# A change to a kernel

A Trainium2 kernel in raw Bass. Each change is traced through the code before it is run; then its result is given, and at the end why.

## The inputs

From the reference program:

~~~python
D_MODEL = 1024
BATCH = 1
SEQ = 256
DEPTH = 1
DEC_BATCH = 8
DEC_SEQ = 1
PAST_LEN = 1024
PAGE_SIZE = 128
GDN_HEADS = 8
GDN_DK = 64
GDN_DV = 64
GDN_CONV = 4
GDN_CHUNK = 64
GDN_QKV = 2 * GDN_HEADS * GDN_DK + GDN_HEADS * GDN_DV
DSA_HEADS = 8
DSA_KV_HEADS = 4
DSA_DH = 64
IDX_HEADS = 4
IDX_DIM = 64
TOPK_MAX = 256
Q_BLOCK = 128
MEM_LEN = 256
MEM_HEADS = 4
MEM_DH = 128
N_BRANCH = 3
BRANCH_W = 512
N_EXPERTS = 32
TOP_K = 4
D_FF = 1024
SWIGLU_LIMIT = 7.0
SWIGLU_ALPHA = 1.702
MOE_BLOCK = 128
EPS = 1e-6
SPLITS = (GDN_QKV, GDN_HEADS * GDN_DV, GDN_HEADS, GDN_HEADS,
          DSA_HEADS * DSA_DH, DSA_KV_HEADS * DSA_DH, DSA_KV_HEADS * DSA_DH,
          IDX_HEADS * IDX_DIM, IDX_DIM, IDX_HEADS,
          MEM_HEADS * MEM_DH, N_BRANCH * D_MODEL)
D_IN = sum(SPLITS)
kernel_name = "hybrid_gdn_dsa_mem_moe_step"
F32 = jnp.float32
gather_rows = jax.vmap(_rows)
~~~

The reference program's inputs, by name, type and shape:

~~~text
x_prompt: float32 [1, 256, 1024]
x_sample: float32 [8, 1, 1024]
cache_k: float32 [1, 80, 128, 4, 64]
cache_v: float32 [1, 80, 128, 4, 64]
cache_k_idx: float32 [1, 80, 128, 64]
cache_mem_k: float32 [1, 8, 256, 4, 128]
cache_mem_v: float32 [1, 8, 256, 4, 128]
state_gdn: float32 [1, 8, 8, 64, 64]
state_conv: float32 [1, 8, 3, 1536]
page_table: int32 [8, 8]
mem_prompt: float32 [1, 256, 1024]
norm_attn: float32 [1, 1024]
w_in: float32 [1, 1024, 6996]
conv_w: float32 [1, 4, 1536]
gdn_a_log: float32 [1, 8]
gdn_dt_bias: float32 [1, 8]
gdn_norm: float32 [1, 64]
norm_mem: float32 [1, 1024]
w_mem_kv: float32 [1, 1024, 1024]
w_branch: float32 [1, 3, 512, 1024]
w_out: float32 [1, 1024, 1024]
norm_ffn: float32 [1, 1024]
w_router: float32 [1, 1024, 32]
b_router: float32 [1, 32]
w_gate_up: float32 [1, 32, 1024, 2048]
b_gate_up: float32 [1, 32, 2048]
w_down: float32 [1, 32, 1024, 1024]
b_down: float32 [1, 32, 1024]
norm_final: float32 [1024]
~~~

## The kernel

This version passes the check below. Parts that the changes do not touch are left out, as marked.

~~~python
from contextlib import ExitStack
import concourse.bass as bass
from concourse import mybir
F32 = mybir.dt.float32
I32 = mybir.dt.int32
ALU = mybir.AluOpType
ACT = mybir.ActivationFunctionType
AX = mybir.AxisListType.X
P = 128
D = 1024
KD = D // P
NP, NS = 256, 8
NT = NP + NS
TOK = [(0, P), (P, P), (NP, NS)]
PAST, PAGE, NPAGES, NPOOL = 1024, 128, 8, 80
L = PAST + 1
NEG = -1e30
TAKEN = -3e38
EPS = 1e-6
NE, TOPK, FF = 32, 4, 1024
SLOTS = 64
HALF = FF // 2
# ... lines 23 to 25 left out
TOP_PROMPT, TOP_SAMPLE = 64, 256
MERGE_ORDER = (2, 1, 0)
MAX_PASSES = -(-NT // SLOTS)
# ... lines 29 to 40 left out
Z0 = OT0 + 12 * NT
# ... lines 42 to 45 left out
ORDERS = {
    "te_steps": [
        ("sv_ps", 1), ("xT_ps", 8), ("memT_ps", 8), ("sidx_scores", 1), ("iw_ps", 1), ("sc8_ps", 1),
        ("iscore_ps", 2), ("mkT_ps", 4), ("tok_ps", 3), ("PTm_ps", 1),
        ("smv_step", 8), ("smvT_ps", 1), ("s64_ps", 1), ("PT64_ps", 1), ("sv_step", 8), ("svT_ps", 1), ("cstate_ps", 1), ("crow_ps", 1),
# ... lines 51 to 67 stand in the diff
        ("conv_ready", 12), ("so_read", 3), ("crow_ready", 1), ("sconv_ready", 12), ("silu_ready", 12), ("dtx_ready", 1),
# ... lines 69 to 75 stand in the diff
SHARED = {}
# ... lines 77 to 81 left out
def program(nc, x_prompt, x_sample, cache_k, cache_v, cache_k_idx, cache_mem_k, cache_mem_v,
# ... lines 83 to 88 left out
    with ctx:
        A = ctx.enter_context(nc.sbuf_tensor("arena", [P, ARENA], F32))
# ... lines 91 to 93 left out
        def S(name):
            if name in SHARED:
                name = SHARED[name][0]
            if name not in sems:
                sems[name] = ctx.enter_context(nc.semaphore(name))
            return sems[name]
        def after(name, count):
            return S(name), SHARED[name][1] + count
        def area(at, *shape):
            n = 1
            for s in shape:
                n *= s
            v = A[:, at:at + n]
            if len(shape) == 2:
                v = v.rearrange("p (a b) -> p a b", a=shape[0])
            if len(shape) == 3:
                v = v.rearrange("p (a b c) -> p a b c", a=shape[0], b=shape[1])
            return v
        bank = [ctx.enter_context(nc.psum_tensor(f"bank{i}", [P, 512], F32)) for i in range(8)]
# ... lines 113 to 115 left out
        before = sb("before", P)
# ... lines 117 to 127 left out
        eps = sb("eps", 1)
        xc_i, ec_i, lv_i, slot_i = (area(KT0 + 128 + 64 * i, 64).bitcast(I32) for i in range(4))
        ptab = sb("ptab", 64, I32)
        svec = area(KT0, P)
        svT = sb("svT", 64)
        gnorm = sb("gnorm", 1)
        alog = sb("alog", 2)
        ssq = sb("ssq", 8)
        rinv = sb("rinv", 8)
        iwtok = sb("iwtok", 8)
        wmix = sb("wmix", 8)
        top8 = sb("top8", 8)
# ... lines 140 to 154 left out
        xraw = area(KV0, 3, 1024)
        memraw = area(KV0 + 3072, 2, 1024)
        sqs = area(KV0 + 5120, 1024)
        proj = area(PT0, NTILES, NT)
        hT = area(HT0, KD, NT)
# ... lines 160 to 182 left out
        sc8 = area(Z0 + 10504, L)
# ... lines 184 to 191 left out
        X = area(Z0 + 7168, 2, 512)
        XT = area(Z0 + 8192, 2, 512)
        T1 = area(Z0 + 9216, 2, 512)
        EG = area(Z0 + 10240, 4, NT)
# ... lines 196 to 201 stand in the diff
        nrm = area(PT0 + GQ * NT, 12, NT)
        sS = area(KV0, 8, 4, 64)
        ksr = area(KV0 + 2048, 512)
        Lm = area(KV0 + 2560, 2, 512)
# ... lines 206 to 214 left out
        mergedT = [area(at, NT) for at in merged_at]
        assert Z0 + 3 * NT <= Z0 + 1024 and KV0 + 5696 + NT <= KT0
        acc = area(Z0 + 2112, 3, 1024)
        sgate = area(KT0 + 896, 2, NT)
# ... lines 219 to 236 left out
        bdn = area(Z0 + 6400, 1024)
# ... lines 238 to 240 left out
        prob = area(PROB0, 3, NE + 1)
        sel = area(Z0 + 8928, 3, NE)
        slotcol = area(SCOL0, 3, NE + 1)
        probT = area(Z0 + 9120, NT)
        rt = area(Z0 + 9384, 4, NE)
        sqs2 = area(Z0 + 9512, 1024)
        npass = sb("npass", 4, I32)
        cntf = sb("cntf", 8)
        ring = area(0, CHUNKS, 2048)
# ... lines 250 to 262 left out
        def piece_view(name):
            i = index[name]
            w = pieces[i][2]
            if w is None:
                return slot[i % RING_SLOTS][:, 0:4096].rearrange("p (k n) -> p k n", k=4)
            return slot[i % RING_SLOTS][:, 0:KD * w].rearrange("p (k n) -> p k n", k=KD)
        def wait_piece(eng, name):
            i = index[name]
            eng.wait_ge(S(f"slot{i % RING_SLOTS}_loaded"), 16 * (i // RING_SLOTS + 1))
# ... lines 272 to 289 left out
        tiles += [("dq", 128 * i, 128, DQ) for i in range(4)]
        tiles += [("mq", 128 * i, 128, MQ + i) for i in range(4)]
# ... lines 292 to 297 left out
        n_proj = {}
# ... lines 299 to 301 left out
        heads_it = [("mem", a, h) for a in range(2) for h in range(4)] + \
# ... lines 303 to 305 left out
        def merge_banks(i):
            if i < 8:
# ... lines 308 to 321 stand in the diff
                    if old in n_proj:
                        sp.wait_ge(S("proj_done"), n_proj[old])
                    else:
                        first = old[0] == "g" and old[-1] == "0"
                        nth = MERGE_ORDER.index(int(old[1] if old[0] == "g" else old[2]))
                        sp.wait_ge(S("br_ps"), KD * nth + (4 if first else KD))
                done = S(f"slot{i % RING_SLOTS}_loaded")
                if name[0:2] == "br":
# ... lines 330 to 332 left out
                    else:
                        rows = src.rearrange("(t u j d) n -> u d t j n", t=2, u=2, j=2)
# ... lines 335 to 340 left out
            def load_gate_up(v, e):
                for j in range(KD):
                    sp.wait_ge(S("gu_free"), v * KD + (j + 1))
                    sp.dma_start(ring[:, j, :], w_gate_up[0, bass.DynSlice(e, 1), j * P:(j + 1) * P, :]
                                 .rearrange("o p n -> (o p) n")).then_inc(S(f"chunk{j}_loaded"), 16)
                sp.wait_ge(S("bias_ps"), v + 1)
                sp.dma_start(brow[0:1, :], b_gate_up[0, bass.DynSlice(e, 1)]).then_inc(S("brow_loaded"), 16)
            def load_down(v, e):
                for j in range(DN):
                    sp.wait_ge(S("dn_free"), v * DN + (j + 1))
                    r0 = j * 2 * P
                    sp.dma_start(ring[:, KD + j, :].rearrange("p (c n) -> p c n", c=2),
# ... lines 353 to 371 stand in the diff
            sp.dma_start(y_sample.rearrange("b o d -> (b o) d"), acc[0:NS, 2, :]).then_inc(S("out_written"), 16)
            sp.wait_ge(S("out_written"), 32)
        @block.gpsimd
        def _(pool):
            n = [0]
            def link(ins):
                n[0] += 1
# ... lines 379 to 387 stand in the diff
            pool.dma_start(alog[0:8, 1:2], gdn_dt_bias.rearrange("o v -> v o")).then_inc(S("small_loaded"), 16)
# ... lines 389 to 473 left out
            for hh in range(2):
                pool.dma_start(ssm_prompt[0, 0].rearrange("(h e) k v -> e k h v", e=2)[hh], St[hh * 64:hh * 64 + 64, :, :])\
                    .then_inc(S("pool_stored"), 16)
            pool.wait_ge(S("sS_ready"), 4)
            for hh in range(2):
                pool.dma_start(ssm_sample[0].rearrange("b (h e) k v -> e k (b h) v", e=2)[hh],
                               sS[hh * 64:hh * 64 + 64, :, :, :].rearrange("p b h v -> p (b h) v")).then_inc(S("pool_stored"), 16)
            pool.wait_ge(*after("og_ready", 4))
            pool.wait_ge(S("pool_stored"), 16 * 7)
# ... lines 483 to 488 stand in the diff
# ... lines 489 to 491 left out
        def _(act):
            n = [0]
            def link(ins):
                n[0] += 1
                ins.then_inc(S("act_done"), 1)
# ... lines 497 to 512 stand in the diff
            def evac(i):
# ... lines 514 to 521 left out
                elif nm == "dq":
                    kv = c // 128
                    t, u = kv // 2, kv % 2
                    link(act.activation(proj[u * 64:u * 64 + 64, DQ + 2 * t, :], b[0:64, 0:NT], ACT.Copy))
# ... lines 526 to 538 stand in the diff
# ... lines 539 to 596 left out
            for i in range(8, 11):
                gate_sigmoid(i)
            act.wait_ge(*after("sconv_ready", 12))
# ... lines 600 to 606 stand in the diff
            link(act.activation(dtx[0:8, :], dtx[0:8, :], ACT.Ln, bias=1.0))
# ... lines 608 to 620 left out
            for hp in range(4):
                act.wait_ge(*after("EG_ps", hp + 1))
                signal(act.activation(EG[:, hp, :], bank[4 + hp % 2][:, 0:NT], ACT.Exp), "EG_ready")
# ... lines 624 to 629 stand in the diff
                signal(act.activation(nrm[:, 4 + t, :], proj[:, GZ + t, :], ACT.Sigmoid), "osq_ready")
# ... lines 631 to 638 stand in the diff
                signal(act.activation(rinv[0:w, j:j + 1], ssq[0:w, j:j + 1], ACT.Sqrt, bias=eps[0:w, :], scale=1.0 / D), "root2_ready")
            for k in range(KD):
                act.wait_ge(*after("h2T_ps", k + 1))
                signal(act.activation(h2T[:, k, :], bank[k % 4][:, 0:NT], ACT.Copy), "h2T_ready")
# ... lines 643 to 648 stand in the diff
            def rows_out(g):
                act.wait_ge(S("xg_ps"), g + 1)
                act.activation(xgs, bank[0][:, :], ACT.Copy).then_inc(S("xgs_ready"), 1)
            def columns_out(g):
                act.wait_ge(S("xgT_ps"), g + 1)
                act.activation(xgT, bank[1][:, :].rearrange("p (a b) -> p a b", a=4), ACT.Copy).then_inc(S("xgT_ready"), 1)
# ... lines 655 to 685 left out
        def _(pe):
            def mm(out, lhsT, rhs, start=True, stop=True, **kw):
                return pe.matmul(out, lhsT, rhs, start=start, stop=stop, **kw)
# ... lines 689 to 702 stand in the diff
                    last = tr(bank[k][:, j * P:(j + 1) * P], memraw[:, j, k * P:(k + 1) * P], P)
                last.then_inc(S("memT_ps"), 1)
            pe.wait_ge(*after("memT_ready", KD))
            def project(i):
# ... lines 707 to 712 left out
                for k in range(KD):
                    if nm in ("mkw", "mvw"):
                        last = mm(bank[i % NPROJ][:, :], memT[:, k, c * P:(c + 1) * P], w[:, k, :], k == 0, k == KD - 1)
# ... lines 716 to 742 stand in the diff
            pe.wait_ge(S("consts_ready"), 1)
            pe.wait_ge(S("proj_evac"), n_proj["idx"])
# ... lines 745 to 772 left out
            for a in range(2):
                if a:
                    pe.wait_ge(S("iscore_read"), a)
                for i in range(4):
                    h0 = (i % 2) * 64
# ... lines 778 to 784 stand in the diff
                if h >= 2:
                    pe.wait_ge(*after("mkT_ready", h - 1))
# ... lines 787 to 1007 left out
            for l in range(6):
                for a in range(2):
                    pe.wait_ge(S("lvl_ready"), 2 * l + a + 1)
                    if l:
                        pe.wait_ge(S("XT_ready"), 2 * (l - 1) + a + 1)
                    else:
                        pe.wait_ge(*after("kv_tok", 8))
                    for h in range(8):
                        for nn in range(2):
                            o = slice(nn * 64, nn * 64 + 64)
# ... lines 1018 to 1030 stand in the diff
            for a in range(2):
                for h in range(8):
                    for nn in range(2):
                        o = slice(nn * 64, nn * 64 + 64)
                        hs = slice(h * 64, (h + 1) * 64)
# ... lines 1036 to 1039 left out
            for c in range(4):
# ... lines 1041 to 1049 left out
                for h in range(8):
# ... lines 1051 to 1056 stand in the diff
                    hs = slice(h * 64, (h + 1) * 64)
# ... lines 1058 to 1065 left out
            for b in range(NS):
                for h in range(8):
                    r = slice((h % 2) * 64, (h % 2) * 64 + 64)
# ... lines 1069 to 1084 stand in the diff
                    r = slice((h % 2) * 64, (h % 2) * 64 + 64)
                    last = mm(bank[2][r, (h // 2) * 8 + b:(h // 2) * 8 + b + 1], sS[r, b, h // 2, :],
# ... lines 1087 to 1092 stand in the diff
            pe.wait_ge(*after("og_ready", 4))
            for i in range(16, 24):
                merge(i)
            pe.wait_ge(S("merge_step"), 24)
            for hf in range(2):
                wait_piece(pe, f"wo{hf}")
# ... lines 1099 to 1111 left out
            pe.wait_ge(*after("h2T_ready", KD))
            pe.wait_ge(S("moe_small"), 16 * 4)
            for j, (c0, w) in enumerate(TOK):
# ... lines 1115 to 1120 stand in the diff
            mm(bank[6][:, NE:2 * NE], ones[:, :], sel[:, 0, :], False, True)
            mm(bank[6][0:NS, 2 * NE:3 * NE], before[0:NS, 0:NS], sel[0:NS, 2, :], True, False)
            mm(bank[6][0:NS, 2 * NE:3 * NE], ones[:, 0:NS], sel[:, 0, :], False, False)
            mm(bank[6][0:NS, 2 * NE:3 * NE], ones[:, 0:NS], sel[:, 1, :], False, True)
# ... lines 1125 to 1143 stand in the diff
            half_rows = (slice(0, SLOTS), slice(SLOTS, P))
# ... lines 1145 to 1195 left out
            def spread(v, j):
# ... lines 1197 to 1201 left out
                for hf in range(2):
# ... lines 1203 to 1209 stand in the diff
                with pe.Fori(0, NE - 1) as e:
# ... lines 1211 to 1226 left out
        def _(ve):
            n = [0]
            def link(ins):
                n[0] += 1
                ins.then_inc(S("ve_done"), 1)
                ve.wait_ge(S("ve_done"), n[0])
            def signal(ins, name):
                ins.then_inc(S(name), 1)
# ... lines 1235 to 1241 stand in the diff
                    signal(ve.tensor_tensor(at, g, product, ALU.mult), "merge_step")
# ... lines 1243 to 1256 stand in the diff
                signal(ve.tensor_scalar(hT[:, k, :], bank[k][:, 0:NT], svT[:, k:k + 1], None, ALU.mult), "hT_ready")
            for k in range(KD):
                ve.wait_ge(*after("memT_ps", k + 1))
                signal(ve.tensor_scalar(memT[:, k, :], bank[k][:, 0:NP], svT[:, 8 + k:9 + k], None, ALU.mult), "memT_ready")
# ... lines 1261 to 1277 left out
                    signal(ve.tensor_copy(dst, proj[s0:s0 + 64, IQ + i // 2, NP:NT]), "Qdi_ready")
# ... lines 1279 to 1310 left out
            def take_eight(rounds):
                for r in range(rounds):
                    link(ve.max(top8[0:8, :], sc8[0:8, :]))
                    link(ve.match_replace(sc8[0:8, :], top8[0:8, :], sc8[0:8, :], TAKEN))
# ... lines 1315 to 1363 left out
            for i in range(len(heads_it)):
# ... lines 1365 to 1374 left out
                if i == SM_IT + 2:
                    ve.wait_ge(S("sm_exp"), 1)
# ... lines 1377 to 1382 stand in the diff
                at = Z0 + 4096 + c * 512
                ins = ve.tensor_copy(A[:, at:at + 8 * 68].rearrange("p (b x) -> p b x", x=68)[:, :, 0:4],
                                     bank[0][:, c * 32:(c + 1) * 32].rearrange("p (b h) -> p b h", h=4))
                if c:
# ... lines 1387 to 1393 stand in the diff
                link(ve.tensor_copy(oT[:, 8 + h, NP:NT], bank[6][:, h * 33:h * 33 + 29:4]))
# ... lines 1395 to 1454 left out
            for t in range(12):
# ... lines 1456 to 1462 stand in the diff
            link(ve.tensor_scalar(proj[0:8, AA, :], proj[0:8, AA, :], 0.0, None, ALU.max))
# ... lines 1464 to 1529 left out
            for l in range(6):
                for a in range(2):
                    if l:
# ... lines 1533 to 1546 stand in the diff
# ... lines 1547 to 1595 left out
                signal(ve.tensor_tensor(sS[:, :, hp, :], sS[:, :, hp, :], bank[6 + hp % 2][:, :].rearrange("p (b v) -> p b v", b=8), ALU.add), "sS_ready")
# ... lines 1597 to 1621 left out
            for j, (c0, w) in enumerate(TOK):
# ... lines 1623 to 1634 left out
# ... lines 1635 to 1641 stand in the diff
                signal(ve.tensor_scalar(prob[0:w, j, 0:NE], prob[0:w, j, 0:NE], cntf[0:w, 7:8], None, ALU.mult), "prob_ready")
            ve.wait_ge(*after("rank_ps", 1))
# ... lines 1644 to 1648 left out
            for m in range(1, MAX_PASSES):
# ... lines 1650 to 1665 stand in the diff
# ... lines 1666 to 1668 left out
            ve.sem_inc(S("yx_ready"), 1)
            ve.sem_inc(S("y_added"), 1)
# ... lines 1671 to 1674 left out
            def choice(e):
                for j, w in tiles_of:
                    nj = j.stop - j.start
                    ve.tensor_tensor(Sg[0:w, j, :], iota_slot[0:w, 0:SLOTS].unsqueeze(1).to_broadcast([w, nj, SLOTS]),
                                     bc(column(SCOL0, j, w, e).unsqueeze(2), w, nj, SLOTS), ALU.is_equal).then_inc(S("Sg_step"), 1)
            def choice_ready(g):
                ve.wait_ge(S("Sg_step"), g * 2 + 2)
                ve.sem_inc(S("Sg_ready"), 1)
# ... lines 1683 to 1698 left out
            def activation(v):
                ve.wait_ge(S("gu_free"), v * KD + 2 * KD)
                ve.tensor_scalar(gate, bank[2][:, :], LIMIT, None, ALU.min).then_inc(S("gate_clipped"), 1)
                ve.tensor_scalar(up, bank[3][:, :], LIMIT, -LIMIT, ALU.min, ALU.max).then_inc(S("up_clipped"), 1)
                ve.wait_ge(S("up_clipped"), v + 1)
                ve.wait_ge(S("moe_sig"), v + 1)
                ve.scalar_tensor_tensor(out=gate, in0=up, scalar=1.0, in1=gate, op0=ALU.add, op1=ALU.mult)\
                    .then_inc(S("gated"), 1)
                ve.wait_ge(S("gated"), v + 1)
                ve.tensor_tensor(gate, gate, sig, ALU.mult).then_inc(S("act_ready"), 1)
            def add_outputs(v):
                for j, (c0, w) in enumerate(TOK):
                    for hf in range(2):
# ... lines 1712 to 1721 stand in the diff
                activation(v0)
                with ve.Fori(0, NE - 1) as e:
# ... lines 1724 to 1726 left out
                    ve.wait_ge(S("xg_ps"), g + 2)
# ... lines 1728 to 1736 left out
# ... lines 1737 to 1742 stand in the diff
            ve.sem_inc(S("acc_final"), 1)
            ve.wait_ge(S("gfin_loaded"), 16)
            for j, (c0, w) in enumerate(TOK):
                ve.wait_ge(*after("root3_ready", j + 1))
# ... lines 1747 to 1772 left out
~~~

## The check

Each version is built for the chip and then run in the instruction-level simulator with its race detector on. The run must end, and the outputs must be finite and agree with the reference within bounds. A version can fail by a data race, a semaphore race, a deadlock, NaN or inf, wrong values, a read of memory that it has not written, or a refusal by the build. The simulator fills memory that was never written with NaN and refuses most reads of bytes that still belong to an earlier tile.

## Change 1, to the kernel above

~~~diff
--- before.py
+++ after.py
@@ -51,17 +51,18 @@
         ("qksum_ps", 8), ("bg_ps", 1), ("G_ps", 1), ("GT_ps", 1), ("EG_ps", 4), ("BEs_ps", 1),
         ("row_ps", 4), ("kk_ps", 2), ("kvtok_ps", 2), ("ksr_ps", 1), ("uw_ps", 2), ("kS_ps", 1),
         ("vnr_ps", 1), ("outer_ps", 4), ("so_ps", 1), ("osum_ps", 4), ("h2T_ps", 8),
-        ("logit_ps", 3), ("rank_ps", 1), ("probT_ps", 1), ("bd_ps", 6),
+        ("logit_ps", 3), ("probT0_ps", 1), ("bd0_ps", 2), ("probT1_ps", 1), ("bd1_ps", 2), ("rank_ps", 1), ("probT2_ps", 1),
+        ("bd2_ps", 2),
     ],
     "act_steps": [
-        ("root_ready", 1), ("relu32_ready", 3), ("mkT_ready", 4), ("tok_ready", 3),
+        ("root_ready", 2), ("relu32_ready", 3), ("mkT_ready", 4), ("tok_ready", 3),
         ("smk_ready", 16), ("sk_ready", 32), ("smv_out", 1), ("sa_exp", 1), ("sv_out", 8), ("csig_ready", 12),
         ("softplus_ready", 1), ("qksq_ready", 8), ("qkroot_ready", 8), ("eG_ready", 1),
         ("EG_ready", 4), ("gam_ready", 2), ("osq_ready", 4), ("oroot_ready", 4), ("root2_ready", 3),
-        ("h2T_ready", 8), ("pexp_ready", 3), ("root3_ready", 3),
+        ("h2T_ready", 8), ("root3_ready", 3),
     ],
     "ve_steps": [
-        ("sv_ready", 1), ("x_normed", 5), ("hT_ready", 8), ("memT_ready", 8), ("Qdi_ready", 8),
+        ("x_normed", 3), ("sv_ready", 1), ("mem_normed", 2), ("hT_ready", 8), ("memT_ready", 8), ("Qdi_ready", 8),
         ("kiT_ready", 8), ("wmix_ready", 1), ("iwtok_ready", 1), ("sc8_read", 3),
         ("ibias_ready", 2), ("Qm_ready", 1), ("QdT_ready", 1), ("sm_nmax", 1),
         ("sm_p", 1), ("PTm_ready", 1), ("bias8_ready", 1), ("sa_nmax", 1), ("sa_p", 1), ("PT64_ready", 2),
@@ -69,7 +70,7 @@
         ("gT_ready", 1), ("qk_ready", 8), ("bg_ready", 2), ("G_ready", 1), ("GL_ready", 1),
         ("GT_ready", 1), ("BEs_ready", 1), ("kk_read", 2), ("kv_tok", 8), ("uw_ready", 4), ("qg_ready", 4),
         ("state0", 1), ("o_read", 1), ("vnT_ready", 1), ("go_ready", 4), ("og_ready", 4), ("x1_ready", 6),
-        ("h2_ready", 3), ("passes_known", 1), ("probT_ready", 1), ("bd_added", 6), ("acc_final", 1),
+        ("h2_ready", 3), ("passes_known", 1), ("bd_added", 6), ("acc_final", 1),
         ("y_ready", 3),
     ],
 }
@@ -196,6 +197,7 @@
         St = area(Z0 + 11296, 4, 64)
         vn = area(Z0 + 11552, 512)
         usol = gamT
+        gate0 = area(Z0 + 7168, KD, NT)
         dtx = area(Z0 + 7168, NT)
         dtn = area(Z0 + 7168 + NT, NT)
         wT = area(Z0 + 5120, 4, 256)
@@ -308,14 +310,19 @@
                 return bank[i % 2], bank[6 + i % 2]
             if 12 <= i < 16:
                 return bank[4 + i % 2], bank[6 + i % 2]
+            if i >= 16:
+                return bank[7 if i < 20 else i % 2], bank[2 + i % 2]
             return bank[i % 2], bank[2 + i % 2]
-        EARLY_ROUNDS = 20
+        EARLY_ROUNDS = 12
         SM_IT = 8
         @block.sync
         def _(sp):
+            sp.dma_start(svec[0:8, :], norm_attn.rearrange("o (r c) -> (o r) c", c=P)).then_inc(S("svec_loaded"), 16)
+            sp.dma_start(svec[8:16, :], norm_mem.rearrange("o (r c) -> (o r) c", c=P)).then_inc(S("svec_loaded"), 16)
+            sp.dma_start(svec[16:64, :], conv_w[0].rearrange("i (r c) -> (i r) c", c=P)).then_inc(S("svec_loaded"), 16)
             sp.dma_start(xraw[:, 0:2, :], x_prompt[0].rearrange("(a p) d -> p a d", p=P)).then_inc(S("x_loaded"), 16)
             sp.dma_start(xraw[0:NS, 2, :], x_sample.rearrange("b o d -> (b o) d")).then_inc(S("x_loaded"), 16)
-            sp.dma_start(memraw, mem_prompt[0].rearrange("(a p) d -> p a d", p=P)).then_inc(S("x_loaded"), 16)
+            sp.dma_start(memraw, mem_prompt[0].rearrange("(a p) d -> p a d", p=P)).then_inc(S("mem_loaded"), 16)
             for i, (name, src, w) in enumerate(pieces):
                 if i >= RING_SLOTS:
                     old = pieces[i - RING_SLOTS][0]
@@ -353,19 +360,24 @@
                                  w_down[0, bass.DynSlice(e, 1), r0:r0 + 2 * P, :]
                                  .rearrange("o (c p) n -> p (o c) n", p=P)).then_inc(S(f"chunk{KD + j}_loaded"), 16)
             sp.wait_ge(S("x1_ps"), 6)
+            sp.wait_ge(S("pool_stored"), 16 * 7)
             sp.sem_inc(S("gu_free"), KD)
             sp.sem_inc(S("dn_free"), DN)
             sp.sem_inc(S("bias_ps"), 1)
-            sp.wait_ge(*after("passes_known", 1))
-            passes = sp.value_load(npass[0:1, 0:1], min_val=1, max_val=MAX_PASSES)
+            passes = sp.alloc_register("sp_passes")
+            sp.reg_mov(passes, 1)
             with sp.Fori(0, passes) as q:
                 v0 = sp.snap(q * NE)
                 load_gate_up(v0, 0)
-                with sp.Fori(0, NE - 1) as e:
+                load_down(v0, 0)
+                sp.wait_ge(*after("passes_known", 1))
+                sp.reg_load(passes, npass[0:1, 0:1])
+                load_gate_up(v0 + 1, 1)
+                with sp.Fori(0, NE - 2) as e:
                     v = sp.snap(q * NE + e)
-                    e1 = sp.snap(e + 1)
-                    load_gate_up(v + 1, e1)
-                    load_down(v, e)
+                    e1, e2 = sp.snap(e + 1), sp.snap(e + 2)
+                    load_gate_up(v + 2, e2)
+                    load_down(v + 1, e1)
                 load_down(v0 + (NE - 1), NE - 1)
             sp.wait_ge(*after("y_ready", 3))
             sp.dma_start(y_prompt[0].rearrange("(a p) d -> p a d", p=P), acc[:, 0:2, :]).then_inc(S("out_written"), 16)
@@ -379,9 +391,6 @@
                 ins.then_inc(S("pool_done"), 1)
                 pool.wait_ge(S("pool_done"), n[0])
             pool.dma_start(ptab[0:1, :], page_table.rearrange("(o b) n -> o (b n)", o=1)).then_inc(S("ptab_loaded"), 16)
-            pool.dma_start(svec[0:8, :], norm_attn.rearrange("o (r c) -> (o r) c", c=P)).then_inc(S("small_loaded"), 16)
-            pool.dma_start(svec[8:16, :], norm_mem.rearrange("o (r c) -> (o r) c", c=P)).then_inc(S("small_loaded"), 16)
-            pool.dma_start(svec[16:64, :], conv_w[0].rearrange("i (r c) -> (i r) c", c=P)).then_inc(S("small_loaded"), 16)
             pool.dma_start(gnorm[0:64, :], gdn_norm.rearrange("o v -> v o")).then_inc(S("small_loaded"), 16)
             pool.dma_start(gnorm[64:128, :], gdn_norm.rearrange("o v -> v o")).then_inc(S("small_loaded"), 16)
             pool.dma_start(alog[0:8, 0:1], gdn_a_log.rearrange("o v -> v o")).then_inc(S("small_loaded"), 16)
@@ -483,6 +492,7 @@
             pool.dma_start(acc[:, 0:2, :], x_prompt[0].rearrange("(a p) d -> p a d", p=P)).then_inc(S("xagain_loaded"), 16)
             pool.dma_start(acc[0:NS, 2, :], x_sample.rearrange("b o d -> (b o) d")).then_inc(S("xagain_loaded"), 16)
             pool.dma_start(gffn, norm_ffn[0].partition_broadcast(P)).then_inc(S("moe_small"), 16)
+            pool.wait_ge(S("merge_step"), 24)
             pool.dma_start(brt, b_router[0].partition_broadcast(P)).then_inc(S("moe_small"), 16)
             pool.dma_start(wr, w_router[0].rearrange("(k p) n -> p k n", p=P)).then_inc(S("moe_small"), 16)
             pool.dma_start(bdn[0:NE, :], b_down[0]).then_inc(S("moe_small"), 16)
@@ -497,16 +507,24 @@
                 act.wait_ge(S("act_done"), n[0])
             def signal(ins, name):
                 ins.then_inc(S(name), 1)
-            act.wait_ge(S("x_loaded"), 48)
+            act.wait_ge(S("x_loaded"), 32)
             act.wait_ge(S("ident_ready"), 1)
-            for j, (t, m) in enumerate([(xraw[:, 0, :], P), (xraw[:, 1, :], P), (xraw[:, 2, :], NS),
-                                        (memraw[:, 0, :], P), (memraw[:, 1, :], P)]):
-                link(act.activation(sqs[0:m, :], t[0:m, :], ACT.Square, accum_out=ssq[0:m, j:j + 1]))
-            for j, m in enumerate([P, P, NS, P, P]):
-                link(act.activation(rinv[0:m, j:j + 1], ssq[0:m, j:j + 1], ACT.Sqrt, bias=eps[0:m, :], scale=1.0 / D))
-            act.sem_inc(S("root_ready"), 1)
+            rows = [(xraw[:, 0, :], P), (xraw[:, 1, :], P), (xraw[:, 2, :], NS), (memraw[:, 0, :], P), (memraw[:, 1, :], P)]
+            for first, last in ((0, 3), (3, 5)):
+                if first:
+                    act.wait_ge(S("mem_loaded"), 16)
+                for j in range(first, last):
+                    t, m = rows[j]
+                    link(act.activation(sqs[0:m, :], t[0:m, :], ACT.Square, accum_out=ssq[0:m, j:j + 1]))
+                for j in range(first, last):
+                    m = rows[j][1]
+                    link(act.activation(rinv[0:m, j:j + 1], ssq[0:m, j:j + 1], ACT.Sqrt, bias=eps[0:m, :], scale=1.0 / D))
+                act.sem_inc(S("root_ready"), 1)
             def gate_sigmoid(i):
                 act.wait_ge(S("gate_ps"), i + 1)
+                if i >= 16:
+                    signal(act.activation(gate0[:, i - 16, :], merge_banks(i)[0][:, 0:NT], ACT.Sigmoid), "sgate_ready")
+                    return
                 if i >= 2:
                     act.wait_ge(S("merge_step"), i - 1)
                 signal(act.activation(sgate[:, i % 2, :], merge_banks(i)[0][:, 0:NT], ACT.Sigmoid), "sgate_ready")
@@ -526,13 +544,13 @@
                     signal(act.activation(proj[u * 64:u * 64 + 64, DQ + 2 * t + 1, :], b[64:128, 0:NT], ACT.Copy), "proj_evac")
                 else:
                     signal(act.activation(proj[0:m, dst, :], b[0:m, 0:NT], ACT.Copy), "proj_evac")
-            for i in range(n_proj["dq"]):
+            for i in range(n_proj["mq"]):
                 evac(i)
             act.wait_ge(*after("sidx_scores", 1))
             act.activation(relu32[0:32, 0:512], bank[6][0:32, :], ACT.Relu).then_inc(S("relu32_ready"), 1)
             act.activation(relu32[0:32, 512:1024], bank[7][0:32, :], ACT.Relu).then_inc(S("relu32_ready"), 1)
             act.activation(relu32[0:32, 1024:1025], bank[3][0:32, 0:1], ACT.Relu).then_inc(S("relu32_ready"), 1)
-            for i in range(n_proj["dq"], n_proj["k"]):
+            for i in range(n_proj["mq"], n_proj["k"]):
                 evac(i)
             act.wait_ge(S("proj_evac"), n_proj["mvw"])
             act.dma_start(memk_prompt[0, 0].rearrange("(a p) h d -> p a (h d)", p=P), mk).then_inc(S("act_stored"), 16)
@@ -600,7 +618,7 @@
             for t in range(12):
                 signal(act.activation(nrm[:, t, :], conv[:, t, :], ACT.Sigmoid), "csig_ready")
             gate_sigmoid(11)
-            act.wait_ge(S("small_loaded"), 112)
+            act.wait_ge(S("small_loaded"), 64)
             link(act.activation(proj[0:8, BE, :], proj[0:8, BE, :], ACT.Sigmoid))
             act.wait_ge(*after("dtx_ready", 1))
             link(act.activation(dtx[0:8, :], dtx[0:8, :], ACT.Exp, scale=-1.0))
@@ -624,6 +642,8 @@
             for a in range(2):
                 act.wait_ge(S("gdiff_ready"), a + 1)
                 signal(act.activation(gamT[:, a, :], gamT[:, a, :], ACT.Exp), "gam_ready")
+            for i in range(16, 24):
+                gate_sigmoid(i)
             for t in range(4):
                 act.wait_ge(*after("go_ready", t + 1))
                 link(act.activation(nrm[:, 8 + t, :], oT[:, t, :], ACT.Square))
@@ -631,8 +651,6 @@
             for t in range(4):
                 act.wait_ge(*after("osum_ps", t + 1))
                 signal(act.activation(nrm[:, 8 + t, :], bank[t][:, 0:NT], ACT.Sqrt, bias=eps[:, :], scale=1.0 / 64), "oroot_ready")
-            for i in range(16, 24):
-                gate_sigmoid(i)
             for j, (c0, w) in enumerate(TOK):
                 act.wait_ge(*after("x1_ready", 2 * (j + 1)))
                 link(act.activation(sqs2[0:w, :], acc[0:w, j, :], ACT.Square, accum_out=ssq[0:w, j:j + 1]))
@@ -643,6 +661,8 @@
             for j, (c0, w) in enumerate(TOK):
                 act.wait_ge(S("lmax_ready"), j + 1)
                 signal(act.activation(prob[0:w, j, 0:NE], logit[0:w, j, :], ACT.Exp, bias=cntf[0:w, j:j + 1]), "pexp_ready")
+                act.wait_ge(*after(f"probT{j}_ps", 1))
+                signal(act.activation(probT[0:NE, c0:c0 + w], bank[7][0:NE, c0:c0 + w], ACT.Copy), "probT_ready")
             act.wait_ge(*after("passes_known", 1))
             passes = act.value_load(npass[0:1, 0:1], min_val=1, max_val=MAX_PASSES)
             act.sem_inc(S("xgT_ready"), 1)
@@ -689,14 +709,15 @@
             def tr(out, in_, m):
                 return pe.transpose(out, in_, ident[0:m, 0:m])
             pe.wait_ge(S("ident_ready"), 1)
-            pe.wait_ge(S("small_loaded"), 112)
+            pe.wait_ge(S("svec_loaded"), 48)
             tr(bank[7][:, 0:64], svec[0:64, :], 64).then_inc(S("sv_ps"), 1)
-            pe.wait_ge(*after("x_normed", 5))
+            pe.wait_ge(*after("x_normed", 3))
             pe.wait_ge(*after("sv_ready", 1))
             for k in range(KD):
                 for j, (c0, w) in enumerate(TOK):
                     last = tr(bank[k][:, c0:c0 + w], xraw[0:w, j, k * P:(k + 1) * P], w)
                 last.then_inc(S("xT_ps"), 1)
+            pe.wait_ge(*after("mem_normed", 2))
             for k in range(KD):
                 pe.wait_ge(*after("hT_ready", k + 1))
                 for j in range(2):
@@ -716,27 +737,32 @@
                     else:
                         last = mm(bank[i % NPROJ][0:m, 0:NT], w[:, k, c:c + m], hT[:, k, :], k == 0, k == KD - 1)
                 last.then_inc(S("proj_done"), 1)
+            def merge_gate(i):
+                nb, d = MERGE_ORDER[i // KD], i % KD
+                if d % 4 == 0:
+                    wait_piece(pe, f"g{nb}{d // 4}")
+                wg = piece_view(f"g{nb}{d // 4}")
+                if i >= 2:
+                    pe.wait_ge(S("sgate_ready"), i if 16 < i < 20 else i - 1)
+                for k in range(KD):
+                    last = mm(merge_banks(i)[0][:, 0:NT], wg[:, k, (d % 4) * P:(d % 4 + 1) * P], hT[:, k, :], k == 0, k == KD - 1)
+                last.then_inc(S("gate_ps"), 1)
             def merge(i):
                 nb, d = MERGE_ORDER[i // KD], i % KD
+                if nb != MERGE_ORDER[2]:
+                    merge_gate(i)
                 if d == 0:
                     wait_piece(pe, f"br{nb}")
                     if nb == 1:
                         pe.wait_ge(S("br1_part"), 48)
-                if d % 4 == 0:
-                    wait_piece(pe, f"g{nb}{d // 4}")
-                wb, wg = piece_view(f"br{nb}"), piece_view(f"g{nb}{d // 4}")
-                gate_bank, br_bank = merge_banks(i)
-                if i >= 2:
-                    pe.wait_ge(S("sgate_ready"), i - 1)
-                for k in range(KD):
-                    last = mm(gate_bank[:, 0:NT], wg[:, k, (d % 4) * P:(d % 4 + 1) * P], hT[:, k, :], k == 0, k == KD - 1)
-                last.then_inc(S("gate_ps"), 1)
+                wb = piece_view(f"br{nb}")
+                br_bank = merge_banks(i)[1]
                 if i >= 2:
                     pe.wait_ge(S("merge_step"), i - 1)
                 for c in range(4):
                     last = mm(br_bank[:, 0:NT], wb[:, c, d * P:(d + 1) * P], oT[:, 4 * nb + c, :], c == 0, c == 3)
                 last.then_inc(S("br_ps"), 1)
-            for i in range(n_proj["dq"]):
+            for i in range(n_proj["mq"]):
                 project(i)
             pe.wait_ge(*after("Qdi_ready", 8))
             pe.wait_ge(S("idx_loaded"), 16 * 64)
@@ -778,7 +804,7 @@
                     last = mm(bank[4 + i % 2][:, (i // 2) * 256:(i // 2) * 256 + 256],
                               proj[h0:h0 + 64, IQ + i // 2, a * P:(a + 1) * P], proj[h0:h0 + 64, IK, 0:NP])
                 last.then_inc(S("iscore_ps"), 1)
-            for i in range(n_proj["dq"], n_proj["k"]):
+            for i in range(n_proj["mq"], n_proj["k"]):
                 project(i)
             pe.wait_ge(S("proj_evac"), n_proj["k"])
             for h in range(4):
@@ -1018,13 +1044,16 @@
                             hs = slice(h * 64, (h + 1) * 64)
                             last = mm(bank[4 + a][o, hs], Lm[o, a, hs], X[o, a, hs])
                     last.then_inc(S("T1_ps"), 1)
+                if l == 0:
+                    continue
                 for a in range(2):
-                    pe.wait_ge(S("T1_ready"), 2 * l + a + 1)
+                    pe.wait_ge(S("T1_ready"), 2 * (l - 1) + a + 1)
                     for h in range(8):
                         for nn in range(2):
                             o = slice(nn * 64, nn * 64 + 64)
                             hs = slice(h * 64, (h + 1) * 64)
-                            mm(bank[0 + a][o, hs], XT[o, a, hs], T1[o, a, hs])
+                            if l < 5:
+                                mm(bank[0 + a][o, hs], XT[o, a, hs], T1[o, a, hs])
                             last = mm(bank[2 + a][o, hs], T1[o, a, hs], XT[o, a, hs])
                     last.then_inc(S("T2_ps"), 1)
             pe.wait_ge(S("XT_ready"), 12)
@@ -1051,6 +1080,7 @@
                     r = slice((h % 2) * 64, (h % 2) * 64 + 64)
                     last = mm(bank[4 + h % 2][o, (h // 2) * 64:(h // 2) * 64 + 64], wT[r, h // 2, cs], St[r, h // 2, :])
                 last.then_inc(S("wS_ps"), 1)
+                merge_gate(16 + c)
                 pe.wait_ge(S("vn_ready"), 2 * c + 2)
                 for h in range(8):
                     r = slice((h % 2) * 64, (h % 2) * 64 + 64)
@@ -1069,16 +1099,20 @@
                     last = mm(bank[2][r, (h // 2) * 8 + b:(h // 2) * 8 + b + 1], sS[r, b, h // 2, :],
                               conv[r, 4 + h // 2, NP + b:NP + b + 1])
             last.then_inc(S("kS_ps"), 1)
+            merge_gate(20)
             pe.wait_ge(*after("vnT_ready", 1))
             for t in range(4):
                 last = tr(bank[3][0:8, t * P:(t + 1) * P], vnT[:, t, :], P)
             last.then_inc(S("vnr_ps"), 1)
+            merge_gate(21)
             for hp in range(4):
                 pe.wait_ge(S("vnx_ready"), hp + 1)
                 for hh in range(2):
                     h = 2 * hp + hh
                     last = mm(bank[6 + hp % 2][hh * 64:hh * 64 + 64, :], ksr[0:8, h * 64:(h + 1) * 64], vnx[0:8, hh, :])
                 last.then_inc(S("outer_ps"), 1)
+                if hp < 2:
+                    merge_gate(22 + hp)
                 pe.wait_ge(S("sS_ready"), hp + 1)
             for b in range(NS):
                 for h in range(8):
@@ -1087,6 +1121,7 @@
                               conv[r, h // 2, NP + b:NP + b + 1])
             last.then_inc(S("so_ps"), 1)
             pe.wait_ge(*after("go_ready", 4))
+            pe.wait_ge(S("sgate_ready"), 24)
             for t in range(4):
                 pe.wait_ge(*after("osq_ready", t + 1))
                 mm(bank[t][:, 0:NT], blockones[:, :], nrm[:, 8 + t, :]).then_inc(S("osum_ps"), 1)
@@ -1115,6 +1150,15 @@
                 for k in range(KD):
                     last = mm(bank[4][0:w, j * NE:(j + 1) * NE], h2T[:, k, c0:c0 + w], wr[:, k, :], k == 0, k == KD - 1)
                 last.then_inc(S("logit_ps"), 1)
+            def down_biases(j, ps, out_banks):
+                c0, w = TOK[j]
+                pe.wait_ge(S("prob_ready"), j + 1)
+                tr(bank[7][0:NE, c0:c0 + w], prob[0:w, j, 0:NE], w).then_inc(S(ps[0]), 1)
+                pe.wait_ge(S("probT_ready"), j + 1)
+                for hf in range(2):
+                    mm(out_banks[hf][0:w, :], probT[0:NE, c0:c0 + w], bdn[0:NE, hf * 512:(hf + 1) * 512]).then_inc(S(ps[1]), 1)
+            down_biases(0, ("probT0_ps", "bd0_ps"), (bank[0], bank[1]))
+            down_biases(1, ("probT1_ps", "bd1_ps"), (bank[2], bank[3]))
             pe.wait_ge(S("sel_ready"), 3)
             mm(bank[6][:, 0:NE], before[:, :], sel[:, 0, :])
             mm(bank[6][:, NE:2 * NE], before[:, :], sel[:, 1, :], True, False)
@@ -1125,19 +1169,7 @@
             mm(bank[6][0:1, 3 * NE:4 * NE], ones[:, 0:1], sel[:, 0, :], True, False)
             mm(bank[6][0:1, 3 * NE:4 * NE], ones[:, 0:1], sel[:, 1, :], False, False)
             mm(bank[6][0:1, 3 * NE:4 * NE], ones[0:NS, 0:1], sel[0:NS, 2, :], False, True).then_inc(S("rank_ps"), 1)
-            pe.wait_ge(S("prob_ready"), 3)
-            for j, (c0, w) in enumerate(TOK):
-                last = tr(bank[7][0:NE, c0:c0 + w], prob[0:w, j, 0:NE], w)
-            last.then_inc(S("probT_ps"), 1)
-            pe.wait_ge(*after("probT_ready", 1))
-            i = 0
-            for j, (c0, w) in enumerate(TOK):
-                for hf in range(2):
-                    if i >= 2:
-                        pe.wait_ge(*after("bd_added", i - 1))
-                    mm(bank[i % 2][0:w, :], probT[0:NE, c0:c0 + w], bdn[0:NE, hf * 512:(hf + 1) * 512]).then_inc(S("bd_ps"), 1)
-                    i += 1
-            pe.wait_ge(*after("bd_added", 6))
+            down_biases(2, ("probT2_ps", "bd2_ps"), (bank[5], bank[4]))
             pe.wait_ge(*after("passes_known", 1))
             passes = pe.value_load(npass[0:1, 0:1], min_val=1, max_val=MAX_PASSES)
             pe.sem_inc(S("SwT_ps"), 1)
@@ -1203,7 +1235,9 @@
                     mm(bank[6 + hf][:, :], SwT[half_rows[hf], c0:c0 + P], yx[half_rows[hf], :]).then_inc(S("add_ps"), 1)
             with pe.Fori(0, passes) as q:
                 v0, g0 = pe.snap(q * NE), pe.snap(q * (NE + 1))
+                pe.wait_ge(*after("bd_added", 1))
                 gather(g0)
+                pe.wait_ge(*after("bd_added", 6))
                 transpose_tokens(g0)
                 gate_up(v0, g0, {6: lambda: gather(g0 + 1)})
                 transpose_tokens(g0 + 1)
@@ -1235,7 +1269,8 @@
             def bc(ap, *shape):
                 return ap.to_broadcast(list(shape))
             def merge(i):
-                at, product, g = mergedT[i % KD], merge_banks(i)[1][:, 0:NT], sgate[:, i % 2, :]
+                at, product = mergedT[i % KD], merge_banks(i)[1][:, 0:NT]
+                g = gate0[:, i - 16, :] if i >= 16 else sgate[:, i % 2, :]
                 ve.wait_ge(S("sgate_ready"), i + 1)
                 ve.wait_ge(S("br_ps"), i + 1)
                 if i < KD:
@@ -1243,14 +1278,18 @@
                 else:
                     link(ve.tensor_tensor(g, g, product, ALU.mult))
                     signal(ve.tensor_tensor(at, at, g, ALU.add), "merge_step")
-            ve.wait_ge(*after("sv_ps", 1))
-            signal(ve.tensor_copy(svT[:, :], bank[7][:, 0:64]), "sv_ready")
-            ve.wait_ge(*after("root_ready", 1))
-            for j, m in enumerate([P, P, NS, P, P]):
-                link(ve.reciprocal(rinv[0:m, j:j + 1], rinv[0:m, j:j + 1]))
-            for j, (t, m) in enumerate([(xraw[:, 0, :], P), (xraw[:, 1, :], P), (xraw[:, 2, :], NS),
-                                        (memraw[:, 0, :], P), (memraw[:, 1, :], P)]):
-                signal(ve.tensor_scalar(t[0:m, :], t[0:m, :], rinv[0:m, j:j + 1], None, ALU.mult), "x_normed")
+            rows = [(xraw[:, 0, :], P), (xraw[:, 1, :], P), (xraw[:, 2, :], NS), (memraw[:, 0, :], P), (memraw[:, 1, :], P)]
+            for first, last, name in ((0, 3, "x_normed"), (3, 5, "mem_normed")):
+                ve.wait_ge(*after("root_ready", 1 if first == 0 else 2))
+                for j in range(first, last):
+                    m = rows[j][1]
+                    link(ve.reciprocal(rinv[0:m, j:j + 1], rinv[0:m, j:j + 1]))
+                for j in range(first, last):
+                    t, m = rows[j]
+                    signal(ve.tensor_scalar(t[0:m, :], t[0:m, :], rinv[0:m, j:j + 1], None, ALU.mult), name)
+                if first == 0:
+                    ve.wait_ge(*after("sv_ps", 1))
+                    signal(ve.tensor_copy(svT[:, :], bank[7][:, 0:64]), "sv_ready")
             ve.wait_ge(*after("sv_ready", 1))
             for k in range(KD):
                 ve.wait_ge(*after("xT_ps", k + 1))
@@ -1377,6 +1416,10 @@
                     link(ve.reciprocal(mx2[0:32, 3:4], mx2[0:32, 2:3]))
                     signal(ve.tensor_scalar(S32[0:32, :], S32[0:32, :], mx2[0:32, 3:4], None, ALU.mult), "sm_p")
                 norm(i)
+                if i % 2 == 0:
+                    link(ve.max(top8[0:8, :], sc8[0:8, :]))
+                else:
+                    link(ve.match_replace(sc8[0:8, :], top8[0:8, :], sc8[0:8, :], TAKEN))
                 ptout(i)
             ve.wait_ge(*after("PTm_ps", 1))
             for c in range(2):
@@ -1387,7 +1430,7 @@
                     signal(ins, "PTm_ready")
                 else:
                     link(ins)
-            take_eight(TOP_SAMPLE // 8 - EARLY_ROUNDS)
+            take_eight(TOP_SAMPLE // 8 - EARLY_ROUNDS - len(heads_it) // 2)
             signal(ve.tensor_scalar(sc8[0:8, :], sc8[0:8, :], -2.9e38, NEG, ALU.is_gt, ALU.mult), "bias8_ready")
             ve.wait_ge(*after("smvT_ps", 1))
             for h in range(4):
@@ -1456,7 +1499,7 @@
                 ve.wait_ge(*after("csig_ready", t + 1))
                 signal(ve.tensor_tensor(conv[:, t, :], conv[:, t, :], nrm[:, t, :], ALU.mult), "silu_ready")
             merge(11)
-            ve.wait_ge(S("small_loaded"), 112)
+            ve.wait_ge(S("small_loaded"), 64)
             link(ve.tensor_scalar(proj[0:8, AA, :], proj[0:8, AA, :], alog[0:8, 1:2], None, ALU.add))
             link(ve.tensor_scalar(dtn[0:8, :], proj[0:8, AA, :], -1.0, None, ALU.mult))
             signal(ve.tensor_tensor(dtx[0:8, :], dtn[0:8, :], proj[0:8, AA, :], ALU.max), "dtx_ready")
@@ -1533,14 +1576,22 @@
                         ve.wait_ge(S("T1_ps"), 2 * (l - 1) + a + 1)
                     signal(ve.tensor_tensor(Lm[:, a, :].rearrange("p (h c) -> p h c", h=8), MT[:, a, :].rearrange("p (h c) -> p h c", h=8),
                                             level[:, l * 64:(l + 1) * 64].unsqueeze(1).to_broadcast([P, 8, 64]), ALU.mult), "lvl_ready")
+                if l == 0:
+                    for a in range(2):
+                        ve.wait_ge(S("T1_ps"), a + 1)
+                        link(ve.tensor_tensor(X[:, a, :], X[:, a, :], bank[4 + a][:, :], ALU.subtract))
+                        signal(ve.tensor_tensor(XT[:, a, :], XT[:, a, :], Lm[:, a, :], ALU.subtract), "XT_ready")
+                    ve.wait_ge(S("XT_ready"), 2)
+                    continue
                 for a in range(2):
                     ve.wait_ge(S("T1_ps"), 2 * l + a + 1)
-                    if l:
-                        ve.wait_ge(S("T2_ps"), 2 * (l - 1) + a + 1)
+                    if l > 1:
+                        ve.wait_ge(S("T2_ps"), 2 * (l - 2) + a + 1)
                     signal(ve.tensor_copy(T1[:, a, :], bank[4 + a][:, :]), "T1_ready")
                 for a in range(2):
-                    ve.wait_ge(S("T2_ps"), 2 * l + a + 1)
-                    link(ve.tensor_tensor(X[:, a, :], X[:, a, :], bank[0 + a][:, :], ALU.subtract))
+                    ve.wait_ge(S("T2_ps"), 2 * (l - 1) + a + 1)
+                    if l < 5:
+                        link(ve.tensor_tensor(X[:, a, :], X[:, a, :], bank[0 + a][:, :], ALU.subtract))
                     signal(ve.tensor_tensor(XT[:, a, :], XT[:, a, :], bank[2 + a][:, :], ALU.subtract), "XT_ready")
             for a in range(2):
                 ve.wait_ge(*after("uw_ps", a + 1))
@@ -1635,7 +1686,7 @@
                 link(ve.tensor_tensor(eq, eq, cum, ALU.mult))
                 signal(ve.tensor_tensor(sel[0:w, j, :], gt, eq, ALU.add), "sel_ready")
                 ve.wait_ge(S("sel_ready"), j + 1)
-                ve.wait_ge(*after("pexp_ready", j + 1))
+                ve.wait_ge(S("pexp_ready"), j + 1)
                 link(ve.tensor_tensor(prob[0:w, j, 0:NE], prob[0:w, j, 0:NE], sel[0:w, j, :], ALU.mult))
                 link(ve.reduce_sum(cntf[0:w, 6:7], prob[0:w, j, 0:NE], AX))
                 link(ve.reciprocal(cntf[0:w, 7:8], cntf[0:w, 6:7]))
@@ -1650,16 +1701,6 @@
                 link(ve.tensor_scalar(cntf[0:1, m:m + 1], cntf[0:1, 0:1], float(m * SLOTS), None, ALU.is_gt))
             link(ve.reduce_sum(cntf[0:1, 6:7], cntf[0:1, 1:MAX_PASSES], AX))
             signal(ve.tensor_scalar(npass[0:1, 0:1], cntf[0:1, 6:7], 1.0, None, ALU.add), "passes_known")
-            ve.wait_ge(*after("probT_ps", 1))
-            signal(ve.tensor_copy(probT[0:NE, :], bank[7][0:NE, 0:NT]), "probT_ready")
-            i = 0
-            for j, (c0, w) in enumerate(TOK):
-                for hf in range(2):
-                    ve.wait_ge(*after("bd_ps", i + 1))
-                    signal(ve.tensor_tensor(acc[0:w, j, hf * 512:(hf + 1) * 512], acc[0:w, j, hf * 512:(hf + 1) * 512],
-                                            bank[i % 2][0:w, :], ALU.add), "bd_added")
-                    i += 1
-            ve.wait_ge(*after("bd_added", 6))
             ve.wait_ge(*after("passes_known", 1))
             passes = ve.value_load(npass[0:1, 0:1], min_val=1, max_val=MAX_PASSES)
             link(ve.memset(prob[:, :, NE:NE + 1], 0.0))
@@ -1712,10 +1753,16 @@
                         at = acc[0:w, j, hf * HALF:(hf + 1) * HALF]
                         ve.wait_ge(S("add_ps"), v * 6 + (2 * j + hf + 1))
                         ve.tensor_tensor(at, at, bank[6 + hf][0:w, :], ALU.add).then_inc(S("y_added"), 1)
+            choice(0)
+            choice_ready(0)
+            for i, (j, hf) in enumerate([(j, hf) for j in range(3) for hf in range(2)]):
+                w = TOK[j][1]
+                at = acc[0:w, j, hf * HALF:(hf + 1) * HALF]
+                ve.wait_ge(*after(f"bd{j}_ps", hf + 1))
+                signal(ve.tensor_tensor(at, at, bank[(0, 1, 2, 3, 5, 4)[i]][0:w, :], ALU.add), "bd_added")
+            ve.wait_ge(*after("bd_added", 6))
             with ve.Fori(0, passes) as q:
                 v0, g0 = ve.snap(q * NE), ve.snap(q * (NE + 1))
-                choice(0)
-                choice_ready(g0)
                 ve.wait_ge(S("xg_ps"), g0 + 1)
                 choice(1)
                 choice_ready(g0 + 1)
@@ -1737,6 +1784,9 @@
                 ve.tensor_scalar(slotcol[:, 0:2, :], slotcol[:, 0:2, :], -float(SLOTS), None, ALU.add).then_inc(S("next_pass"), 1)
                 ve.tensor_scalar(slotcol[0:NS, 2, :], slotcol[0:NS, 2, :], -float(SLOTS), None, ALU.add).then_inc(S("next_pass"), 1)
                 ve.wait_ge(S("next_pass"), q * 2 + 2)
+                ve.wait_ge(S("xg_ps"), g0 + (NE + 1))
+                choice(0)
+                choice_ready(g0 + (NE + 1))
             last_v = ve.snap(passes * NE)
             add_outputs(last_v)
             ve.wait_ge(S("y_added"), last_v * 6 + 7)
~~~

### Trace

1. Hunks in order.
- Step tables: `probT_ps`, `bd_ps` split per tile around `rank_ps`; `root_ready` becomes 2; `pexp_ready`, `probT_ready` leave the shared lists; `x_normed` 3, `sv_ready`, `mem_normed` 2.
- `gate0` at Z0+7168, 8×264. Merge banks for i>=16: gate 7 or i%2, branch 2+i%2. `EARLY_ROUNDS` 12.
- SP: svec loads, `mem_loaded`, wait on `pool_stored`, register `passes`, reordered expert loads. Pool: svec loads gone, new wait on `merge_step`.
- ACT: norms in two groups, `mq` evacuated earlier, `small_loaded` 64, early gate sigmoids, probT copy.
- PE: same split, `merge_gate` inside the state phase, level 0 shortcut, `down_biases`.
- VE: matching changes, top-8 rounds inside the head loop, `choice(0)` moved.

2. Norm start. Pool small loads were 7×16=112; three moved, leaving 4×16=64. SP gives `svec_loaded` 48, which PE awaits. `x_loaded` has two DMAs, 32; memraw has its own 16. ACT links each op, then increments `root_ready`. VE emits 3 `x_normed`, `sv_ready`, 2 `mem_normed`, in list order. PE writes bank 7 in the xT loop only after `sv_ready`, and reads memraw after `mem_normed` 2. VE reaches that before any hT wait, so no cycle.

3. Earlier `mq`. PE and ACT both use `n_proj["mq"]` as first end and second start, so tile order and `proj_evac` counts match. Does a score matmul into bank 3 meet an unread projection? `NPROJ` and the matmul lines are left out; this cannot be settled on the printed text.

4. Top-8. `take_eight` early 12; in the loop even i does `max`, odd i does `match_replace`. The head list starts with 8 mem items; with 16 DSA items it is 24, giving 12 rounds; afterwards 32-12-12=8. Total 32. Both ops are linked, so `top8` is settled between them. Any even length up to 40 gives 32 as well.

5. Solver, level 0. PE computes Lm.T@X into bank 4+a. If X and XT start as identity (initialisation left out, but needed by this inversion), the old T1 was Lm.T, the old X update XT.T@T1 equals T1, and the XT update T1.T@XT equals Lm. New lines subtract bank 4+a and Lm: same values.
Counts: `XT_ready` 1,2 at l=0. At l=1, `T1_ps` 3,4; VE copies to T1 with no `T2_ps` wait, as T1 is unused before; `T1_ready` 1,2; PE waits 2(l-1)+a+1 = 1,2; `T2_ps` 1,2. At l=2 the copy waits `T2_ps` 1,2, protecting T1. At l=5 `T2_ps` reaches 10 and `XT_ready` 12, the value PE awaits. Lm rewritten at l=1 after VE read it: `ve.wait_ge(S("XT_ready"), 2)` closes it. Bank 4+a is rewritten at l=1 after `XT_ready` a+1, past the linked X subtract. X skipped at l=5 has no later printed reader.

6. Early gates. `gate0` spans Z0+7168 to 9280, over X, XT and 64 columns of T1. Sigmoid 16 needs `gate_ps` 17, which PE raises after wS of c=0, behind all its solver reads. VE's T1 and XT writes precede `XT_ready` 12, awaited by PE. Whether other state-phase buffers lie there is in left-out lines.
bdn (Z0+6400..7424) overlaps `gate0`; the new pool wait `merge_step` 24 precedes brt, wr and bdn. VE and PE reach merge 24 without those loads, so no cycle.

7. Gate banks. i=16 waits `sgate_ready` 15; 17, 18, 19 wait 17, 18, 19, so each earlier sigmoid has left bank 7. i=20 uses bank 0, wait 19; i=21 bank 1, wait 20, so sigmoid 19 has left bank 7 before the outer product hp=1 writes it. i=22 waits 21, bank 0 free; i=23 waits 22, bank 1 free. osum rewrites banks 0..3 after `sgate_ready` 24. Branch banks 2/3 follow `og_ready` 4, after ACT's roots.
Open: is bank 0 free of prompt output when `merge_gate(20)` runs before the `vnT_ready` wait? The wait on `o_read` would stand in left-out lines. The same for bank 7 during the c loop.
ACT reaches sigmoid 16 after gam, with no wait on the c loop, so PE's wait at c=1 resolves. Pieces g00 and g01 wait on earlier pieces' `br_ps`, at most 16.

8. Router tail. PE: tr(0), wait `probT_ready` 1, bd0, tr(1), bd1, rank, tr(2), bd2: exactly the te_steps order. ACT: pexp j, wait probT{j}_ps, copy. VE at j=1 waits pexp 2, which waits tr(0), which needs only `prob_ready` 1. Rank needs `sel_ready` 3, which VE emits before pexp 3. No cycle. Bank 7 is written again only after `probT_ready` j+1. bd2 writes banks 5 and 4; bank 4 held logits, and `prob_ready` 3 follows their use. VE reads (0,1,2,3,5,4), the same map.
The transposes write fp32 to PSUM and ACT copies to SBUF, both legal.

9. Expert loop entry. Gather fills bank 0 after `bd_added` 1; bank 1 and later ones follow `bd_added` 6. `choice(0)` now comes before the bias adds, so it is unordered with bd2's reads of probT and bdn; only an overlap of Sg with those would matter, and Sg's address is left out. VE gives `Sg_ready` before waiting on bd, so no cycle.
Pass end: the pass makes 33 gathers; the wait `xg_ps` g0+33 precedes the Sg rewrite, and `choice_ready(g0+33)` waits 2(g0+33)+2 `Sg_step`, matching two steps per choice. The last pass leaves one unused `Sg_ready`, harmless. `next_pass` orders slotcol first.

10. SP loads: GU0, D0, GU1, then e=0: GU2, D1; e=15: GU17, D16; e=29: GU31, D30; finally D31. GU2 waits `gu_free` 17 upward, i.e. PE consumed GU1, already loaded; D0 is loaded too. No cycle. Early loads after `x1_ps` 6 write the ring: mergedT reads are complete, sS and St stores are covered by `pool_stored` 112. brow's place is left out.
The loop bound is a live register: initial 1, reloaded in the body before the back edge. If the bound is re-read there, two or more passes work; a frozen 1 would hang only when an expert exceeds 64 slots, against a mean of 264·4/32=33.

11. Weighing. All printed counts close. Remaining risks are bank 0 at `merge_gate(20)`, Sg or `gate0` overlap, and the register bound. The riskiest new access is `gate0` over X and XT, closed by `pe.wait_ge(S("XT_ready"), 12)` ahead of the gate matmuls and by sigmoid's wait on `gate_ps`. A pass is expected; a race in an unseen bank or area would be the next likeliest outcome.

Verdict before the run: it passes the check (chance of passing: 71 in 100).

### Result

The version passed the check.

## Why change 1 passed

A near version failed with a data race:

~~~text
RaceCondition: Single-core race (core 0)
WRITE(arena) without proper synchronization with prior op READ(arena) that updates pool_stored to 96, but this WRITE only waited on pool_stored >= 0. Both are SDMA packets (numbered per (queue, engine) ring, over the whole run, in the order their producers registered them): prior is packets on SWDGE queue 0 (qPoolDynamic) engines 0,1,2,3,4,5,6,7,8,9,10,11,12,13,14,15 (#221 on engine 0); current is packets on HWDGE queue of SP (qSPDynamicHW) engines 0,1,2,3,4,5,6,7,8,9,10,11,12,13,14,15 (#39 on engine 0): different DMA queues, and nothing but a waited semaphore orders packets across queues. Rem [cut]
[cut]
~~~

From that version to this one:

~~~diff
--- before.py
+++ after.py
@@ -361,4 +361,5 @@
                                  .rearrange("o (c p) n -> p (o c) n", p=P)).then_inc(S(f"chunk{KD + j}_loaded"), 16)
             sp.wait_ge(S("x1_ps"), 6)
+            sp.wait_ge(S("pool_stored"), 16 * 7)
             sp.sem_inc(S("gu_free"), KD)
             sp.sem_inc(S("dn_free"), DN)
~~~

It could most easily have broken at SP's expert weight loads. They write `ring = area(0, CHUNKS, 2048)`, while Pool's state stores still read `sS` in the same arena.

The earlier kernel placed `sp.wait_ge(*after("passes_known", 1))` before every expert load. That count comes after the router, whose matmuls wait for `moe_small`. Pool issues those loads only after `pool.wait_ge(S("pool_stored"), 16 * 7)`, so the stores were covered indirectly. Change 1 moves `load_gate_up(v0, 0)` and `load_down(v0, 0)` ahead of `passes_known`, which removes that cover. `sp.wait_ge(S("x1_ps"), 6)` evidently does not supply it.

The near version differs by one line. Its message names a Pool-queue READ that takes `pool_stored` to 96, the sixth of seven stores, and an SP-queue WRITE that "only waited on pool_stored >= 0". The store is likely the first half of `ssm_sample`, read from `sS`, because two `ssm_sample` stores are the last printed before the 112 wait. The chunk being written is not named. The added `sp.wait_ge(S("pool_stored"), 16 * 7)` waits for the full 112.

The rule comes from the message: nothing but a waited semaphore orders packets across queues. The Trainium skill's DMA page agrees that a DMA has landed only at its full count.

On a chip. No chip run of this version is shown, and a pass in the simulator leaves that open.

The trace in hindsight. The forecast was right. Step 10 decided it: "sS and St stores are covered by `pool_stored` 112". It did not say that moving `passes_known` made this line necessary, and step 11 ranked `gate0` as the riskiest access instead. Step 3 (`NPROJ`), step 4 (24 heads), step 6 (other buffers), step 7 (banks 0 and 7, piece order), step 9 (Sg's address) and step 10 (brow, the loop bound) rested on left-out lines or guesses. The pass shows no simulator fault from these on the test's inputs. A second pass of the loop is not shown to have run.

To carry over. When DMA loads move ahead of a wait, list every store on another queue that still reads the overwritten bytes and was ordered only through that wait, and look for a direct wait on the stores' full count.
